# Two transformer layers with local and grouped-query attention and Strassen output projections

A Trainium2 kernel in Tile, and a series of changes to it. Each change is traced through the code, then its result is given.

The activations stay in SBUF as a high and a low float32r part, `HTh` and `HTl`, and projections take three matmuls per weight chunk on the tensor engine, as in `split3`. `mixer_a` and `mixer_b` run attention step by step: `mix` threads projection entries between the attention entries, and `post` and `later` delay evacuations, DMAs and head ends by counted pulses and steps. `dense_phase` calls `strassen_out`, which builds the output projection from weight sums that `weight_sums` prepared in the DRAM tiles `tD`, and then applies the gated `ple` part, with layer 0 also storing the rotary tables in `ropeD`. Tiles come from pools whose tags share a few slots, a slot changes hands when all accesses of its old tile are done, and tracked dependencies between engines and DMAs order reads after writes.

## The inputs

The reference program's inputs, by name, type and shape:

~~~text
x: float32 [1, 1024, 1024]
p: float32 [2, 1, 1024, 256]
norm_g: float32 [2, 1024]
a_w_in: float32 [1, 1024, 4096]
a_rpb: float32 [1, 16, 15, 31]
a_w_out: float32 [1, 1024, 1024]
b_w_in: float32 [1, 1024, 2560]
b_q_norm: float32 [1, 64]
b_k_norm: float32 [1, 64]
b_w_out: float32 [1, 1024, 1024]
ple_norm_g: float32 [2, 1024]
ple_w_gate: float32 [2, 1024, 1024]
ple_w_proj: float32 [2, 256, 1024]
final_norm_g: float32 [1024]
~~~

## The kernel

This version passes the check below. Parts that the changes do not touch are left out, as marked.

~~~python
import math
from contextlib import ExitStack
import numpy as np
import concourse.bass as bass
import concourse.tile as tile
from concourse import mybir
from concourse._compat import with_exitstack
from concourse.masks import make_identity
F32 = mybir.dt.float32
F32R = mybir.dt.float32r
BF16 = mybir.dt.bfloat16
I32 = mybir.dt.int32
AF = mybir.ActivationFunctionType
ALU = mybir.AluOpType
AX = mybir.AxisListType
PSUM = bass.MemoryType.PSUM
DRAM = bass.MemoryType.DRAM
NT = 8
KC = 8
D = 1024
HD = 64
NH = 16
EPS = 1e-6
BIG = 1e30
SEED = 0x5F3759DF - (1 << 22) - (1 << 31)
WSLOTS = 4
CA = (1.0, 0.5, 1.25, 1.0, 0.75)
CB = (1.25, 1.0, 2.0, 0.5, 1.0)
CN = (1.5, 0.0, 1.0, 1.0, 1.5)
DG, DR, DQ, DY, NP = 1, 2, 2, 1, 8
KT, KN = 2, 4
DO = (2, 3)
DD = ((3, 2), (3, 2))
DT = (5, 2)
FIN = (4, 4)
HOLD = 2
WARM = (8, 8)
THIRDS = {0: ((0, 1, 2), (0, 2, 1)), 1: ((0, 1, 2), (0, 1, 2))}
DP = 1
KD, KS = 3, 4
QD = (2, 5, 8)
QS_AT = 5
QO = (4, 6)
AGE, LAG = 3, 3
YS = (11, 11)
YLOAD_A, YLOAD_B = 0, 118
OPEN3 = 5
ULOAD = 5
TAGS_A = [("th", 512, 2), ("tb", 640, 2), None, ("G", 512, 3)]
TAGS_B = [("th", 512, 2)]
# ... lines 51 to 68 left out
UNIT = {n: i for i, n in enumerate(weight_units())}
def tokens(a):
    return a.reshape(16, 8, 8, -1).transpose(1, 0, 2, 3).reshape(8, 128, -1)
def untokens(a):
    return a.reshape(8, 16, 8, -1).transpose(1, 0, 2, 3).reshape(1024, -1)
def lay_out(inp):
    g = {k: np.asarray(v) for k, v in inp.items()}
    W = np.empty((len(UNIT), 128, 1024), np.float32)
# ... lines 77 to 124 left out
    def swap(v):
        return v.reshape(2, 2, 16)[:, ::-1].reshape(64)
# ... lines 127 to 134 left out
def trunk(ctx, tc, x, wts, rpb, gains, hgains, mask, rope, gain0, out):
    nc = tc.nc
    sync, act, dve, pool, pe = nc.sync, nc.scalar, nc.vector, nc.gpsimd, nc.tensor
    glob = ctx.enter_context(tc.tile_pool(name="glob", bufs=1))
    wp1 = ctx.enter_context(tc.tile_pool(name="wp1", bufs=WSLOTS))
    stg = ctx.enter_context(tc.tile_pool(name="stg", bufs=2))
    dram = ctx.enter_context(tc.tile_pool(name="dram", bufs=1, space=DRAM))
    ctx.enter_context(tc.manual_schedule())
    ident = glob.tile([128, 128], F32, name="ident")
    make_identity(nc, ident)
    HTh = glob.tile([128, NT, KC, 128], F32R, name="HTh")
    HTl = glob.tile([128, NT, KC, 128], F32R, name="HTl")
    xD = dram.tile([NT, 128, D], F32, name="xD")
    yD = [[dram.tile([NT, 128, 8, 128], F32, name=f"yD{l}{c}") for c in "hl"] for l in range(2)]
    tD = [{n: dram.tile([2, 128, 1024], F32, name=f"tD{l}{n}") for n in ("t1", "t2", "t3", "t4")} for l in range(2)]
    ppD = [dram.tile([NT, 128, D], F32, name=f"ppD{l}") for l in range(2)]
    def bcast(ap, offset, n, parts=128):
        return bass.AP(tensor=ap.tensor, offset=ap.offset + offset, ap=[[0, parts], [1, n]])
    class Weights:
        def __init__(self):
# ... lines 155 to 160 left out
            self.alloc = {1: lambda: [wp1.tile([128, 1024], F32R, name=f"w{c}1") for c in "hl"]}
# ... lines 162 to 170 left out
        def stage(self, force=False):
            if not force and self.clock - self.last < self.lag:
                return
            while self.staged < len(self.q) and self.staged < self.split + 2:
# ... lines 175 to 177 left out
                s = stg.tile([128, 1024], F32, name="wstage")
# ... lines 179 to 220 left out
    WQ = Weights()
# ... lines 222 to 254 left out
    class Later:
        def __init__(self):
            self.l = []
        def add(self, n, f):
            self.l.append([n, f])
        def tick(self):
            for e in list(self.l):
                e[0] -= 1
                if e[0] <= 0:
                    self.l.remove(e)
                    e[1]()
        def flush(self):
            for e in self.l:
                e[1]()
            self.l = []
    post = Later()
    def mm(ps, a, b, first, last):
        pe.matmul(ps, a, b, start=first, stop=last, skip_group_check=True)
    def split3(ps, ah, al, bh, bl, first, last):
        mm(ps, ah, bh, first, False)
        mm(ps, ah, bl, False, False)
        mm(ps, al, bh, False, last)
    def rsqrt_ops(dst, half, wk):
        n = dst.shape[1]
        hi = half.bitcast(I32)
# ... lines 280 to 289 left out
        return ops
    def rsqrt(dst, half, wk):
        for f in rsqrt_ops(dst, half, wk):
            f()
    def pulse():
        WQ.pump()
        post.tick()
    def mix(att, dense, lead=0, hold=0):
        for f, _ in dense[:lead]:
            f()
            pulse()
        kept = dense[len(dense) - hold:]
        dense = list(dense[lead:len(dense) - hold])
        total = sum(c for _, c in dense)
        span = sum(c for _, c in att)
        spent = done = 0.0
        for f, c in att:
            f()
            pulse()
            done += c
            while dense and spent < total * done / span - 1e-6:
                d, c = dense.pop(0)
                d()
                spent += c
        for f, _ in dense + kept:
            f()
            pulse()
    def chunks(n, size):
        return [(i, min(i + size, n)) for i in range(0, n, size)]
# ... lines 319 to 323 left out
            def f(k0=k0, k1=k1):
                if k0 == 0:
                    st["ps"] = alloc()
                wh, wl = WQ.get(key)
                rh = HTh[:, 4 * hf:4 * hf + 4]
                rl = HTl[:, 4 * hf:4 * hf + 4]
                for k in range(k0, k1):
                    c = slice(k * 128, (k + 1) * 128)
                    split3(st["ps"], wh[:, c], wl[:, c], rh[:, :, k, :], rl[:, :, k, :], k == 0, k == KC - 1)
                if k1 == KC:
                    if release:
                        WQ.done(*release)
                    evac(st["ps"])
# ... lines 337 to 345 left out
            def f(k0=k0, k1=k1):
                if k0 == 0:
                    st["ps"] = alloc()
                for n, i in enumerate(thirds[k0 // kstep] if thirds else ()):
                    for k in range(k0, k1):
                        wh, wl = WQ.get(keys[k // per])
                        c = slice((k % per) * ncol, (k % per + 1) * ncol)
                        a, b = ((HTh, wh), (HTh, wl), (HTl, wh))[i]
                        mm(st["ps"], a[:, t, k, :], b[:, c], n == 0 and k == 0, n == 2 and k == nk - 1)
                for k in range(k0, k1) if not thirds else ():
                    wh, wl = WQ.get(keys[k // per])
                    c = slice((k % per) * ncol, (k % per + 1) * ncol)
                    split3(st["ps"], HTh[:, t, k, :], HTl[:, t, k, :], wh[:, c], wl[:, c], k == 0, k == nk - 1)
                if k1 == nk:
                    if release:
                        WQ.done(*release)
                    evac(st["ps"])
            items.append((f, 3 * (ncol / 2.4 + 3) * (k1 - k0)))
        return items
    def load_gain(pl, i, bufs):
        gt = pl.tile([128, D], F32, name="gain", bufs=bufs)
        sync.dma_start(gt, bcast(gains, i * D, D))
        return gt
    def norm_r(sb, sq, t, n):
        wk = sb.tile([128, 8], F32, name="wkn", bufs=2)
        st = sb.tile([128, 4], F32, name="stn", bufs=3)
# ... lines 372 to 382 left out
    def to_ht(pt, t, xn, cs=(0, 1)):
        for c in cs:
            ps = pt.tile([128, 4, 128], F32, name="t")
# ... lines 386 to 389 left out
    def head_end(sb, h, hf, rs, Ops, ylive, layer, gg, talloc):
        pair = h // 2
        b = (h % 2) * 64
        if h % 2 == 0:
            Y = sb.tile([128, 512], F32, name="Y", bufs=2)
            rb = sb.tile([128, 512], F32, name="rb", bufs=2)
            r8 = sb.tile([128, 8], F32, name="r8", bufs=4)
# ... lines 397 to 401 left out
        def rows():
            r8T = sb.tile([128, 32], F32, name="r8T", bufs=2)
            dve.transpose(r8T.rearrange("p (a c) -> p a c", a=4), r8[:, None].to_broadcast([128, 4, 8]))
            rD = dram.tile([8, 128], F32, name="rD", bufs=4)
            for b in range(4):
                post.add(DD[layer][1], lambda b=b: sync.dma_start(rD[:, 32 * b:32 * b + 32], r8T[32 * b:32 * b + 8]))
            for i in range(2):
                post.add(DD[layer][1], lambda i=i: sync.dma_start(
                    rb[64 * i:64 * i + 64], bass.AP(tensor=rD.tensor, offset=rD.offset + 512 * i, ap=[[0, 64], [1, 512]])))
# ... lines 411 to 436 left out
        else:
            post.add(DO[layer], evac)
        if h % 2 == 0:
            return None
        G = gg.pop((pair, hf))
        del ylive[pair, hf]
        def fin_last():
            dve.tensor_tensor(Y, Y, G, ALU.mult)
            if "rb" not in tail:
                post.l = [e for e in post.l if e[1] is not across]
                across()
            dve.tensor_tensor(Y, Y, tail["rb"], ALU.mult)
            y3 = Y.rearrange("p (t c) -> p t c", t=4)
            ts = slice(4 * hf, 4 * hf + 4)
            act.activation(HTh[:, ts, 7, :], y3, AF.Copy)
            dve.tensor_tensor(HTl[:, ts, 7, :], y3, HTh[:, ts, 7, :], ALU.subtract)
        def fin():
            yhi, ylo = rb.bitcast(F32R), Y.bitcast(F32R)
            def store(c, src):
                sync.dma_start(yD[layer][c][4 * hf:4 * hf + 4, :, pair, :].rearrange("t p c -> p t c"),
                               src.rearrange("p (t c) -> p t c", t=4))
            def split():
                act.activation(yhi, Y, AF.Copy)
                dve.tensor_tensor(ylo, Y, yhi, ALU.subtract)
                post.add(2, lambda: (store(0, rb), store(1, Y)))
            pool.tensor_tensor(Y, Y, G, ALU.mult)
            pool.tensor_tensor(Y, Y, rb, ALU.mult)
            if pair < 4 and hf == 1:
                post.add(YS[layer] + 2, lambda: store(0, Y))
            else:
                post.add(YS[layer], split)
        return fin_last if pair == 7 else fin
    def gate_items(key, pair, hf, alloc, sb, gg):
        def evac(ps):
            th = sb.tile([128, 512], F32, name="th", bufs=2)
            G = sb.tile([128, 512], F32, name="G", bufs=3)
# ... lines 473 to 475 left out
            def fold():
                dve.scalar_tensor_tensor(G, th, 1.0, G, op0=ALU.add, op1=ALU.mult)
            post.add(DG, fold)
        return proj_T((key, pair), hf, alloc, evac, release=[(key, pair)] if hf else ())
    def pp_items(l, alloc, sb, tags, extra=None):
        items = []
        spare = {}
        for hf in range(2):
            for t in range(NT):
                def f(hf=hf, t=t):
                    ps = alloc()
                    wh, wl = WQ.get(("pp", l, hf))
                    for u in range(2):
                        ph, pl = WQ.get(("pt", l, u))
                        c = slice(u * 512, (u + 1) * 512)
                        s = slice(t * 128, (t + 1) * 128)
                        split3(ps, ph[:, s], pl[:, s], wh[:, c], wl[:, c], u == 0, u == 1)
                    if tags[t % len(tags)]:
                        tag, width, n = tags[t % len(tags)]
                        o = sb.tile([128, width], F32, name=tag, bufs=n)[:, :512]
                    else:
                        if not spare:
                            spare[0] = extra().bitcast(F32)
                        o = spare[0][:, (t // 4 % 2) * 512:(t // 4 % 2) * 512 + 512]
                    act.activation(o, ps, AF.Copy)
                    post.add(DP, lambda: sync.dma_start(ppD[l][t, :, hf * 512:(hf + 1) * 512], o))
                    if t == NT - 1:
                        WQ.done(("pp", l, hf))
                        if hf == 1:
                            WQ.done(("pt", l, 0), ("pt", l, 1))
                items.append((f, 1300.0))
        return items
    def weight_sums():
        jobs = []
        def quarter(l, hf, u):
            i = UNIT["out", l, hf, u]
            return wts[i:i + 2]
        def rows(a, i, n):
            return a.rearrange("u p c -> (u p) c")[i * 256 // n:(i + 1) * 256 // n]
        def copy(l, n, src):
            for i in range(4):
                jobs.append(lambda i=i: sync.dma_start(rows(tD[l][n], i, 4), rows(src, i, 4)))
        def plus(l, n, src):
            for i in range(4):
                jobs.append(lambda i=i: pool.dma_start(rows(tD[l][n], i, 4), rows(src, i, 4),
                                                       accum_op=ALU.add, max_dma_last_dim=4096))
        for l in range(2):
            b11, b21, b12, b22 = quarter(l, 0, 0), quarter(l, 0, 2), quarter(l, 1, 0), quarter(l, 1, 2)
            for n, src in (("t1", b11), ("t3", b22), ("t2", b22), ("t4", b21)):
                copy(l, n, src)
            for n, src in (("t1", b12), ("t3", b12), ("t2", tD[l]["t1"]), ("t4", tD[l]["t2"])):
                plus(l, n, src)
        return jobs
    def mixer_a():
        jobs = weight_sums()
        with ExitStack() as es:
            one = es.enter_context(tc.tile_pool(name="aone", bufs=1))
            pd = es.enter_context(tc.tile_pool(name="apd", bufs=2, space=PSUM))
            psS = es.enter_context(tc.tile_pool(name="aps", bufs=2, space=PSUM))
            psT = es.enter_context(tc.tile_pool(name="apt", bufs=2, space=PSUM))
            sb = es.enter_context(tc.tile_pool(name="asb", bufs=2))
            V = one.tile([128, NT, 4, 128], F32R, name="V")
            MK = one.tile([128, 5, 128], F32, name="MK")
            def dalloc():
                return pd.tile([128, 512], F32, name="d")
            def valloc():
                return pd.tile([128, 512], F32, name="d")[:, :256]
            gg, ylive = {}, {}
            QS, KA, KB, TB, RS, SP, OP, UT = {}, {}, {}, {}, {}, {}, {}, {}
# ... lines 545 to 552 left out
            def qk_evac(h, hf):
                def evac(ps):
                    if hf == 0:
                        QS[h] = qkp.tile([128, 1024], F32R, name="QS")
                        KA[h] = qkp.tile([128, 1024], F32R, name="KA")
                        KB[h] = qkp.tile([128, 1024], F32R, name="KB")
# ... lines 559 to 561 left out
                    raw = sb.tile([128, 512], F32, name="th", bufs=2)
# ... lines 563 to 583 left out
            def load_u(h):
                UT[h] = sb.tile([128, 16, 24], F32, name="u", bufs=1)
                sync.dma_start(UT[h], U2[h].rearrange("p (r c) -> p r c", r=16))
            def table(h):
                u = UT.pop(h)
                tb = sb.tile([128, 640], F32, name="tb").rearrange("p (k c) -> p k c", k=5)
                for k, c0 in ((0, 0), (1, 0), (2, 8), (3, 16), (4, 16)):
                    pool.tensor_tensor(tb[:, k].rearrange("p (r c) -> p r c", r=16),
                                       MK[:, k].rearrange("p (r c) -> p r c", r=16),
                                       u[:, :, c0:c0 + 8], ALU.subtract)
                TB[h] = tb
            def near(j):
                return max(j - 1, 0), min(j + 1, NT - 1)
            def f_S(h, j):
                k0, k1 = near(j)
                n = (k1 - k0 + 1) * 128
                ps = psS.tile([128, 512], F32, name="s")
# ... lines 601 to 604 left out
                if j == 0:
                    RS[h] = sb.tile([128, 8], F32, name="rs", bufs=3)
# ... lines 607 to 611 left out
                sp = sb.tile([128, 384], F32, name="sp", bufs=3)
                mn = sb.tile([128, 1], F32, name="mn", bufs=3)
# ... lines 614 to 617 left out
            def f_E(h, j):
                k0, k1 = near(j)
                n = (k1 - k0 + 1) * 128
                sp, mn = SP[h, j]
                act.activation(sp[:, :n], sp[:, :n], AF.Exp, bias=mn, scale=-1.0, accum_out=RS[h][:, j:j + 1])
            def f_T(h, j):
                k0, k1 = near(j)
                m = k1 - k0 + 1
                sp, _ = SP.pop((h, j))
                ps = psT.tile([128, 4, 128], F32, name="t")
                for i in range(m):
                    pe.transpose(ps[:, i], sp[:, i * 128:(i + 1) * 128], ident)
                f0 = k0 * 3 + (j - k0 + 1)
                sl = slice(f0, f0 + 2 * m - 1, 2)
                act.activation(PTh[:, sl], ps[:, :m], AF.Copy)
                dve.tensor_tensor(PTl[:, sl], ps[:, :m], PTh[:, sl], ALU.subtract)
            def talloc():
                return psT.tile([128, 4, 128], F32, name="t")
            def f_AV(h, kb):
                if kb == 0:
                    OP[h] = [None, None]
                j0, j1 = near(kb)
                for hf in range(2):
                    a, b = max(j0, 4 * hf), min(j1, 4 * hf + 3)
                    if a > b:
                        continue
                    first = OP[h][hf] is None
                    if first:
                        OP[h][hf] = psO.tile([128, 512], F32, name="o")
                    o = OP[h][hf][:, (a - 4 * hf) * 128:(b + 1 - 4 * hf) * 128]
                    s0 = kb * 3 + a - kb + 1
                    sl = slice(s0, s0 + b - a + 1)
                    last = kb == (4 if hf == 0 else 7)
                    mm(o, V[:, kb, h % 4], PTh[:, sl], first, False)
                    mm(o, V[:, kb, h % 4], PTl[:, sl], False, last)
                    if last:
                        fin = head_end(sb, h, hf, RS[h][:, 4 * hf:4 * hf + 4], OP[h][hf], ylive, 0, gg, talloc)
                        if fin:
                            later.add(FIN[0], fin)
            e2 = es.enter_context(ExitStack())
            ini = e2.enter_context(tc.tile_pool(name="ini", bufs=1))
            gp = e2.enter_context(tc.tile_pool(name="gp", bufs=1, space=PSUM))
            X = [ini.tile([128, D], F32, name=f"X{t}") for t in range(NT)]
            gT = ini.tile([128, 8], F32, name="gT")
            eps = ini.tile([128, 1], F32, name="eps")
            junk = ini.tile([128, D], BF16, name="junk")
            stat = one.tile([128, 3, 8], F32, name="stat")
            wk = one.tile([128, 27], F32, name="wki")
# ... lines 666 to 693 left out
            U = dram.tile([16, 8, 31, 24], F32, name="U")
# ... lines 695 to 707 left out
            gain = gp.tile([128, 1024], F32, name="gain")
            warm(gain, WARM[0])
            spread()
            warm(pd.tile([128, 512], F32, name="d"), WARM[1])
# ... lines 712 to 775 left out
            psO = es.enter_context(tc.tile_pool(name="apo", bufs=2, space=PSUM))
            qkp = es.enter_context(tc.tile_pool(name="qkp", bufs=2))
            ptp = es.enter_context(tc.tile_pool(name="ptp", bufs=1))
            PTh = ptp.tile([128, NT * 3, 128], F32R, name="PTh")
            PTl = ptp.tile([128, NT * 3, 128], F32R, name="PTl")
# ... lines 781 to 783 left out
            WQ.alloc[3] = lambda: [qkp.tile([128, 1024], F32R, name=n) for n in ("KA", "KB")]
# ... lines 785 to 796 left out
            for h in range(NH):
                att = []
                for j in range(NT):
                    n = h * NT + j
                    def head(h=h, j=j):
# ... lines 802 to 804 left out
                        if h >= 1 and j != 1 and jobs:
                            jobs.pop(0)()
                        if j == ULOAD and h + 2 < NH:
                            load_u(h + 2)
                    att.append((head, CA[0]))
                    att.append((lambda h=h, j=j: f_T(h, j), CA[1]))
                    if n + 1 < len(steps):
                        att.append((lambda n=n: f_E(*steps[n + 1]), CA[2]))
                    if n + 2 < len(steps):
                        att.append((lambda n=n: f_S(*steps[n + 2]), CA[3]))
                    if n >= 2:
                        att += av_and_v(*steps[n - 2])
                    if h == 15 and j >= YLOAD_A:
                        for t in ((j - YLOAD_A,) if j < NT - 1 else range(j - YLOAD_A, NT)):
# ... lines 819 to 824 left out
                if h < NH - 1:
                    dense += qk_items(h + 1)
                p = h // 2
                if h < 14:
                    dense += gate_items("ag", p, h % 2, dalloc, sb, gg)
                elif h == 14:
                    dense += gate_items("ag", 7, 0, dalloc, sb, gg) + gate_items("ag", 7, 1, dalloc, sb, gg)
                else:
                    dense += pp_items(0, dalloc, sb, TAGS_A, lambda: qkp.tile([128, 1024], F32R, name="QS"))
                mix(att, dense, 4 if h == 0 else 0, HOLD if h == NH - 1 else 0)
            post.flush()
            later.flush()
            WQ.cap[3] = 0
    def mixer_b(pend):
        with ExitStack() as es:
            qtp = es.enter_context(tc.tile_pool(name="qtp", bufs=3))
            vp = es.enter_context(tc.tile_pool(name="vp", bufs=3))
            kp = es.enter_context(tc.tile_pool(name="kp", bufs=3))
            one = es.enter_context(tc.tile_pool(name="bone", bufs=1))
            sb = es.enter_context(tc.tile_pool(name="bsb", bufs=2))
            pd = es.enter_context(tc.tile_pool(name="bpd", bufs=1, space=PSUM))
            psS = es.enter_context(tc.tile_pool(name="bps", bufs=2, space=PSUM))
            psT = es.enter_context(tc.tile_pool(name="bpt", bufs=2, space=PSUM))
            psO = es.enter_context(tc.tile_pool(name="bpo", bufs=1, space=PSUM))
            PTh = one.tile([128, NT, 256], F32R, name="PTh")
            PTl = one.tile([128, NT, 256], F32R, name="PTl")
            def dalloc():
                if pro[0]:
                    pro[1] += 1
                    if pro[1] % 2 == 0:
                        return psO.tile([128, 512], F32, name="o")
                return pd.tile([128, 512], F32, name="d")
            gg, ylive = {}, {}
            KA, KB, V, QT, QST, P, RS, OP = {}, {}, {}, {}, {}, {}, {}, {}
            later = Later()
            pro = [False, 0]
            def qalloc():
                pro[1] += 1
                if pro[0] and pro[1] % 2 == 0:
                    return psO.tile([128, 512], F32, name="o")[:, :256]
                return pd.tile([128, 512], F32, name="d")[:, :256]
            def rope_in(dst, raw, tab, eng):
                nh = raw.shape[1] // 64
                t2 = sb.tile([128, 256], F32, name="t2", bufs=1)[:, :nh * 64]
# ... lines 869 to 878 left out
            def load_tab(kind, t):
                tab = sb.tile([128, 2, 64], F32, name="tab", bufs=2)
                sync.dma_start(tab, ropeD[kind, t])
                return tab
            def sumsq(ps, nh, ss):
                t1 = sb.tile([128, 256], F32, name="t1", bufs=1)[:, :nh * 64]
# ... lines 885 to 888 left out
            def finish_norm(ss, tiles):
                wk = sb.tile([128, 96], F32, name="wk", bufs=1)
# ... lines 891 to 904 left out
            def q_items(g, eng):
# ... lines 906 to 908 left out
                for t in range(NT):
                    def evac(ps, t=t):
                        if t % 4 == 0:
                            QT[g, t // 4] = qtp.tile([128, 4, 256], F32, name="qt")
                        if t == 0:
                            st["ss"] = sb.tile([128, 32], F32, name="ss")
# ... lines 915 to 931 left out
            def k_stack(i, raw, hf):
                ps = psT.tile([128, 4, 128], F32, name="t")
# ... lines 934 to 936 left out
                kr = sb.tile([128, 512], F32, name="th")
# ... lines 938 to 951 left out
            def kv_items(i, eng):
                keys = [("bkv", i, 0), ("bkv", i, 1)]
                items = []
                st = {}
                for t in range(NT):
                    def evac(ps, t=t):
                        if t == 0:
                            st["raw"] = qtp.tile([128, NT, 128], F32, name="qt")
                            for j in range(2):
                                V[2 * i + j] = vp.tile([128, NT, 128], F32R, name="V")
                                KA[2 * i + j] = kp.tile([128, 1024], F32R, name="KA")
                                KB[2 * i + j] = kp.tile([128, 1024], F32R, name="KB")
                            st["ss"] = sb.tile([128, 32], F32, name="ss")[:, :16]
                        tab = st.pop("tab")
                        raw = st["raw"]
                        kv = sb.tile([128, 512], F32, name="th")[:, :256]
                        act.activation(kv, ps, AF.Copy)
                        red = sumsq(kv[:, :128], 2, st["ss"][:, 2 * t:2 * t + 2])
                        vs = []
                        for j in range(2):
                            v = V[2 * i + j][:, t]
                            c = kv[:, 128 + 64 * j:192 + 64 * j]
                            act.activation(v[:, :64], c, AF.Copy)
                            vs.append((v, c))
                        def rot():
                            red()
                            rope_in(raw[:, t], kv[:, :128], tab, eng)
                            for v, c in vs:
                                eng.tensor_tensor(v[:, 64:], c, v[:, :64], ALU.subtract)
                        post.add(DR, rot)
                        us = normed(t)
                        if us:
                            finish_norm(st["ss"][:, 2 * us[0]:2 * t + 2],
                                        [(raw[:, u], st["ss"][:, 2 * u:2 * u + 2]) for u in us])
                    def alloc(t=t):
                        st["tab"] = load_tab(1, t)
                        return qalloc()
                    items += proj_N(keys, t, 256, alloc, evac, release=keys if t == NT - 1 else ())
                for hf in range(2):
                    items.append((lambda hf=hf: k_stack(i, st["raw"], hf), 450.0))
                return items
            def q_stack(pair, hf):
                g = pair // 2
                ps = psT.tile([128, 4, 128], F32, name="t")
# ... lines 996 to 998 left out
                raw = sb.tile([128, 512], F32, name="th")
                act.activation(raw, ps.rearrange("p t c -> p (t c)"), AF.Copy)
                for j in range(2):
                    own, oth = slice(64 * j, 64 * j + 64), slice(64 - 64 * j, 128 - 64 * j)
                    qs = sb.tile([128, 512], F32R, name="QS", bufs=3)
# ... lines 1004 to 1011 left out
            WQ.alloc[3] = lambda: [kp.tile([128, 1024], F32R, name=n) for n in ("KA", "KB")]
            steps = [(2 * p + j, hf, t) for p in range(8) for hf in range(2) for j in range(2) for t in range(4)]
            def f_S(h, hf, t):
                g = h // 4
                ps = psS.tile([128, 1024], F32, name="s")
# ... lines 1017 to 1020 left out
                if t == 0:
                    RS[h, hf] = sb.tile([128, 4], F32, name="rs", bufs=3)
                mn = sb.tile([128, 1], F32, name="mn", bufs=3)
                dve.tensor_reduce(mn, ps, axis=AX.X, op=ALU.min)
                P[h, hf, t] = (ps, mn)
            def f_E(h, hf, t):
                ps, mn = P[h, hf, t]
                p = sb.tile([128, 1024], F32, name="P")
                act.activation(p, ps, AF.Exp, bias=mn, scale=-1.0, accum_out=RS[h, hf][:, t:t + 1])
                P[h, hf, t] = p
            def f_T(h, hf, t):
                p = P.pop((h, hf, t))
                c = slice((t % 2) * 128, (t % 2) * 128 + 128)
                for b in range(2):
                    ps = psT.tile([128, 4, 128], F32, name="t")
                    for i in range(4):
                        k = 4 * b + i
                        pe.transpose(ps[:, i], p[:, k * 128:(k + 1) * 128], ident)
                    ks = slice(4 * b, 4 * b + 4)
                    act.activation(PTh[:, ks, c], ps, AF.Copy)
                    dve.tensor_tensor(PTl[:, ks, c], ps, PTh[:, ks, c], ALU.subtract)
            def talloc():
                return psO.tile([128, 512], F32, name="o").rearrange("p (t c) -> p t c", t=4)
            def f_AV(h, hf, t):
                if t == 1:
                    OP[h, hf] = psO.tile([128, 512], F32, name="o")
                o = OP[h, hf][:, (t - 1) * 128:(t + 1) * 128]
                for k in range(NT):
                    mm(o, V[h // 4][:, k], PTh[:, k], t == 1 and k == 0, False)
                for k in range(NT):
                    mm(o, V[h // 4][:, k], PTl[:, k], False, t == 3 and k == NT - 1)
                if t == 3:
                    fin = head_end(sb, h, hf, RS[h, hf], OP.pop((h, hf)), ylive, 1, gg, talloc)
                    if fin:
                        later.add(FIN[1], fin)
# ... lines 1056 to 1060 left out
            pre += [glue(lambda: q_stack(0, 0))] + fill[:5]
            pre += [glue(lambda: f_S(*steps[0]))] + fill[5:6] + [glue(lambda: f_E(*steps[0]))] + fill[6:7]
            pre += [glue(lambda: f_S(*steps[1]))] + fill[7:]
            for i, d in enumerate(pre):
                if i >= 2 and i % 2 == 0 and pend:
                    to_ht(psT, *pend.pop(0))
                if not pend:
                    WQ.hold = ("ple", 1, 0, 0)
# ... lines 1069 to 1071 left out
            for g in range(4):
                att = []
                for n in range(32 * g, 32 * g + 32):
                    h, hf, t = steps[n]
                    av = n >= 2 and n % 2 == 0
                    w = CB if av else CN
                    def turn():
                        if WQ.gate:
                            WQ.gate = False
                        later.tick()
                    att.append((turn, w[0]))
                    if av:
                        att.append((lambda n=n: f_AV(*steps[n - 1]), w[1]))
                    te = [(lambda n=n: f_T(*steps[n]), w[2])]
                    if n + 1 < len(steps):
                        te.append((lambda n=n: f_E(*steps[n + 1]), w[3]))
                    if n % 2 == 0:
                        te.reverse()
                    att += te
                    if n + 2 < len(steps):
                        def scores(n=n):
                            f_S(*steps[n + 2])
                            WQ.gate = n % 2 == 1 if n < 112 else None
                        att.append((scores, w[4]))
                    m = n + QS_AT
                    if m % 8 == 0 and m < len(steps):
                        hn, fn, _ = steps[m]
                        att.append((lambda hn=hn, fn=fn: q_stack(hn // 2, fn), 0.0))
                    if YLOAD_B <= n < YLOAD_B + NT:
                        att.append((lambda t=n - YLOAD_B: load_y(1, t), 0.0))
                if g == 3:
                    att.append((lambda: f_AV(*steps[-1]), CB[1]))
                def gates(p):
                    return [i for hf in range(2) for i in gate_items("bg", p, hf, dalloc, sb, gg)]
                dense = []
                if g > 0:
                    dense += left
                if g < 3:
                    qi = q_items(g + 1, pool)
                    kv = kv_items(1, pool) if g == 1 else [None, None]
                    dense += kv[:-2] + qi[:KS] + [k for k in kv[-2:-1] if k] + qi[KS:8] + [k for k in kv[-1:] if k] + gates(2 * g + 1) + qi[8:]
                    left = gates(2 * g + 2)
                else:
                    WQ.cap[3] = 2
                    dense += gates(2 * g + 1) + pp_items(1, dalloc, sb, TAGS_B)
                mix(att, dense, hold=HOLD if g == 3 else 0)
            post.flush()
            later.flush()
            WQ.gate = None
            WQ.cap[3] = 0
    def strassen_out(l, X, ps_d, ps_t, early):
        xs = x if l == 0 else xD
        es = ExitStack()
        scr = es.enter_context(tc.tile_pool(name="scr", bufs=1))
        q11, q21 = [("out", l, 0, 0), ("out", l, 0, 1)], [("out", l, 0, 2), ("out", l, 0, 3)]
        q12, q22 = [("out", l, 1, 0), ("out", l, 1, 1)], [("out", l, 1, 2), ("out", l, 1, 3)]
        W = {"b11": [WQ.get(k) for k in q11], "b21": [WQ.get(k) for k in q21]}
        SM = [scr.tile([128, 1024], F32, name=f"sum{u}") for u in range(2)]
# ... lines 1130 to 1133 left out
        def fetch_raw(n, u):
            raw[u] = stg.tile([128, 1024], F32, name="wstage")
            sync.dma_start(raw[u], wts[UNIT[q22[u]]] if n == "b22" else tD[l][n][u])
        def halves(name, u, pid, src):
            def hi():
                W.setdefault(name, [None, None])[u] = WQ.alloc[pid]()
                act.activation(W[name][u][0], src(), AF.Copy)
            def lo():
                w = W[name][u]
                dve.tensor_tensor(w[1], src(), w[0], ALU.subtract)
            return hi, lo
        H = {(n, u): halves(n, u, pid, lambda n=n, u=u: SM[u] if n in ("t3", "t1") else raw[u])
             for n, pid in (("t3", 2), ("t2", 1), ("t4", 1), ("t1", 1), ("b22", 2)) for u in range(2)}
        def wh(n, u):
            H[n, u][0]()
        def wl(n, u):
            H[n, u][1]()
        def piece(name):
            return scr.tile([128, 4, 128], F32, name=name, bufs=4)
# ... lines 1153 to 1171 left out
        PLACE = {"s2": (S2, 4, 0), "s3": (S3, 0, 0), "s1": (S1, 0, 1), "q4": (S2, 4, 0)}
# ... lines 1173 to 1214 left out
        todo[2] += [lambda t=t: sync.dma_start(X[t], xs[t]) for t in range(4, 8)]
        def block(ps, t, c, wk, start):
            for k in range(4):
                wh, wl = W[wk][k // 2]
                cc = slice((k % 2) * 512, (k % 2) * 512 + 512)
                split3(ps, HTh[:, t, 4 * c + k, :], HTl[:, t, 4 * c + k, :], wh[:, cc], wl[:, cc],
                       start and k == 0, k == 3)
        def fold(t, c, ps, op):
            xt = X[t][:, 512 * c:512 * c + 512]
            if op is ALU.subtract:
                dve.tensor_tensor(xt, xt, ps, op)
            else:
                dve.tensor_tensor(xt, ps, xt, op)
        Y, P2 = [None] * 4, [None] * 4
        clock = [0]
        def pulse():
            for f in todo.pop(clock[0], ()):
                f()
            clock[0] += 1
        for m in range(4):
            Y[m] = ps_d.tile([128, 512], F32, name="d")
            block(Y[m], m, 0, "b11", True)
            P1[m] = scr.tile([128, 512], F32, name="P1", bufs=4)
            act.activation(P1[m], Y[m], AF.Copy)
            if m == 3:
                WQ.done(*q11)
            pulse()
        for m in range(4):
            P2[m] = ps_t.tile([128, 4, 128], F32, name="t").rearrange("p k c -> p (k c)")
            block(P2[m], m, 1, "b21", True)
            if m == 3:
                WQ.done(*q21)
            pulse()
        for wk, t0, c, xt0, xc, op in (("t2", 4, 0, 0, 1, ALU.subtract), ("t3", 0, 0, 4, 1, ALU.subtract),
                                       ("t4", 4, 1, 4, 0, ALU.add)):
            for m in range(4):
                block(Y[m], t0 + m, c, wk, False)
                fold(xt0 + m, xc, Y[m], op)
                if wk == "t4":
                    early(4, m)
# ... lines 1255 to 1257 left out
        for kind, m in ((5, 0), (5, 1), (3, 0), (5, 2), (3, 1), (5, 3), (3, 2), (3, 3)):
            if kind == 5:
                Y[m] = ps_d.tile([128, 512], F32, name="d")
# ... lines 1261 to 1266 left out
            if clock[0] == 21:
                es.close()
            if (kind, m) == (5, 3):
                WQ.live[1] -= 2
            if (kind, m) == (3, 3):
                WQ.live[2] -= 2
            yield kind, m
    def dense_phase(l):
        with ExitStack() as es:
            one = es.enter_context(tc.tile_pool(name="done", bufs=1))
            ps_d = es.enter_context(tc.tile_pool(name="dps", bufs=4, space=PSUM))
            ps_t = es.enter_context(tc.tile_pool(name="dpt", bufs=4, space=PSUM))
            wp2 = es.enter_context(tc.tile_pool(name=f"wp2{l}", bufs=2))
            X = [one.tile([128, D], F32, name=f"X{t}") for t in range(NT)]
            WQ.alloc[2] = lambda: [wp2.tile([128, 1024], F32R, name=f"w{c}2") for c in "hl"]
# ... lines 1282 to 1286 left out
            def alloc():
                return ps_d.tile([128, 512], F32, name="d")
            def xalloc():
                return sb.tile([128, D], F32, name="xn", bufs=4)
            def salloc():
                return stg.tile([128, D], F32, name="wstage")
# ... lines 1293 to 1297 left out
            junk = one.tile([128, D], BF16, name="junk")
            sa = one.tile([128, 2, 8], F32, name="sa")
# ... lines 1300 to 1304 left out
            def roots(m, k):
                sm = slice(2 * m, 2 * m + 2 * k)
                r = sb.tile([128, 4], F32, name="rn", bufs=4)[:, :2 * k]
                wk = sb.tile([128, 8], F32, name="wkn", bufs=2)
# ... lines 1309 to 1329 left out
            }
            def early(kind, m):
                if kind == 4:
                    square(4 + m, 0)
                if kind == 1 and m < 3:
                    square(m, 0)
                if kind == 1 and m == 3:
                    square(3, 0)
                    WQ.hold = ("ple", l, 1, 0)
                    WQ.stage(True)
            for n, (step, m) in enumerate(strassen_out(l, X, ps_d, ps_t, early)):
                if n == 0:
                    sb = es.enter_context(tc.tile_pool(name="dsb", bufs=2))
                    wp4 = es.enter_context(tc.tile_pool(name=f"wp4{l}", bufs=2))
                    WQ.alloc[4] = lambda: [wp4.tile([128, 1024], F32R, name=f"w{c}4") for c in "hl"]
# ... lines 1345 to 1354 left out
            for kind in ("ple",):
                final = l == 1
                sq = sb.tile([128, 2, NT], F32, name="sq")
                gt = g2
                for hf in range(2):
# ... lines 1360 to 1362 left out
                    PP = {}
                    seq = list(range(NT)) if hf else [0, 4, 1, 5, 2, 6, 3, 7]
                    def gated(t, ps, w):
                        xt = X[t][:, cs][:, w]
                        th = sb.tile([128, 512], F32, name="th")[:, w]
# ... lines 1368 to 1375 left out
                    def last_tile(t, xn):
                        s7 = sb.tile([128, 9], F32, name="s7", bufs=1)
# ... lines 1378 to 1413 left out
                    def load_pp(i):
                        if i < NT:
                            PP[seq[i]] = sb.tile([128, 512], F32, name="pp")
                            sync.dma_start(PP[seq[i]], ppD[l][seq[i], :, cs])
# ... lines 1418 to 1424 left out
                    for t, i in order:
# ... lines 1426 to 1440 left out
                        if l == 0 and hf == 0 and t == seq[-1]:
                            rope_stores = rope_tables(sb)
                        load_pp(seq.index(t) + 2)
                        if l == 0 and hf == 1 and t == 0:
                            rope_stores()
                        if hf == 1 and t == 0:
                            dve.tensor_scalar(sq[:, 0], sq[:, 0], 0.5 / D, 0.5 * EPS, op0=ALU.mult, op1=ALU.add)
                        if hf == 0:
                            act.activation(junk[:, cs], X[t][:, cs], AF.Square, accum_out=sq[:, 0, t:t + 1])
                            if final:
                                pool.tensor_tensor(X[t][:, cs], X[t][:, cs], gt[:, cs], ALU.mult)
                            continue
                        if final or t % 2 == 0:
                            grp = []
                        if l == 0:
                            sync.dma_start(xD[t], X[t])
                        xn = salloc() if l == 0 and t >= 6 else xalloc()
                        act.activation(xn[:, cs], X[t][:, cs], AF.Square, accum_out=sq[:, 1, t:t + 1])
# ... lines 1459 to 1464 left out
                        for i, (u, xn) in enumerate(grp):
                            if final:
                                low_half(pool, xn, X[u], r[:, i:i + 1])
                                high_half(xn, X[u], r[:, i:i + 1], gt)
                                sync.dma_start(out[u], xn)
                            else:
                                dve.scalar_tensor_tensor(xn, X[u], r[:, i:i + 1], gt, op0=ALU.mult, op1=ALU.mult)
# ... lines 1472 to 1474 left out
    def rope_tables(sb):
        hg = sb.tile([128, 512], F32, name="th")
        sync.dma_start(hg[:, :256], bcast(hgains, 0, 256))
        pool.tensor_scalar(hg[:, :128], hg[:, :128], -0.125, None, op0=ALU.mult)
        rt = sb.tile([128, 1024], F32, name="xn", bufs=4)
        sync.dma_start(rt.rearrange("p (i t d) -> p i t d", i=2, t=NT), rope)
        ros = []
        for kind in range(2):
            ro = sb.tile([128, 1024], F32, name="xn", bufs=4)
            for i in range(2):
                gb = hg[:, (2 * kind + i) * 64:(2 * kind + i + 1) * 64][:, None].to_broadcast([128, NT, 64])
                s = slice(i * 512, (i + 1) * 512)
                pool.tensor_tensor(ro[:, s].rearrange("p (t d) -> p t d", t=NT),
                                   rt[:, s].rearrange("p (t d) -> p t d", t=NT), gb, ALU.mult)
            ros.append(ro)
        def stores():
            for kind, ro in enumerate(ros):
                for i in range(2):
                    sync.dma_start(ropeD[kind, :, :, i].rearrange("t p d -> p t d"),
                                   ro[:, i * 512:(i + 1) * 512].rearrange("p (t d) -> p t d", t=NT))
        return stores
    U2 = dram.tile([16, 128, 384], F32, name="U2")
    ropeD = dram.tile([2, NT, 128, 2, 64], F32, name="ropeD")
# ... lines 1498 to 1501 left out
NAMES = ["x", "wts", "rpb", "gains", "hgains", "mask", "rope", "gain0"]
def kernel(**inputs):
# ... lines 1504 to 1507 left out
    aps = [nc.dram_tensor(f"in_{n}", arrays[n].shape, mybir.dt.from_np(arrays[n].dtype), kind="ExternalInput").ap()
           for n in NAMES]
    aps.append(nc.dram_tensor("out", (NT, 128, D), F32, kind="ExternalOutput").ap())
# ... lines 1511 to 1515 left out
~~~

## The check

Each version is built for the chip and then run in the instruction-level simulator with its race detector on. The run must end, and the outputs must be finite and agree with the reference within bounds. A version can fail by a data race (a PSUM bank conflict among them), a semaphore race, a deadlock, NaN or inf, wrong values, a read of memory that it has not written, or a refusal by the build. The simulator fills memory that was never written with NaN and refuses most reads of bytes that still belong to an earlier tile. Tile gives a tile its slot at its first write; tiles of one tag take their slots in the order in which the code first writes them, while other ready work may be reordered; a deadlock over slots is found when the kernel is built.

## Change 1, to the kernel above

~~~diff
--- before.py
+++ after.py
@@ -448,8 +448,16 @@
             dve.tensor_tensor(Y, Y, tail["rb"], ALU.mult)
             y3 = Y.rearrange("p (t c) -> p t c", t=4)
             ts = slice(4 * hf, 4 * hf + 4)
-            act.activation(HTh[:, ts, 7, :], y3, AF.Copy)
-            dve.tensor_tensor(HTl[:, ts, 7, :], y3, HTh[:, ts, 7, :], ALU.subtract)
+            def hi():
+                act.activation(HTh[:, ts, 7, :], y3, AF.Copy)
+            def lo():
+                dve.tensor_tensor(HTl[:, ts, 7, :], y3, HTh[:, ts, 7, :], ALU.subtract)
+            if hf == 0:
+                post.add(3, hi)
+                post.add(5, lo)
+            else:
+                hi()
+                lo()
         def fin():
             yhi, ylo = rb.bitcast(F32R), Y.bitcast(F32R)
             def store(c, src):
@@ -834,6 +842,7 @@
                 mix(att, dense, 4 if h == 0 else 0, HOLD if h == NH - 1 else 0)
             post.flush()
             later.flush()
+            post.flush()
             WQ.cap[3] = 0
     def mixer_b(pend):
         with ExitStack() as es:
@@ -1028,7 +1037,7 @@
                 p = sb.tile([128, 1024], F32, name="P")
                 act.activation(p, ps, AF.Exp, bias=mn, scale=-1.0, accum_out=RS[h, hf][:, t:t + 1])
                 P[h, hf, t] = p
-            def f_T(h, hf, t):
+            def f_T(h, hf, t, between=()):
                 p = P.pop((h, hf, t))
                 c = slice((t % 2) * 128, (t % 2) * 128 + 128)
                 for b in range(2):
@@ -1037,6 +1046,9 @@
                         k = 4 * b + i
                         pe.transpose(ps[:, i], p[:, k * 128:(k + 1) * 128], ident)
                     ks = slice(4 * b, 4 * b + 4)
+                    if b == 0:
+                        for d in between:
+                            d()
                     act.activation(PTh[:, ks, c], ps, AF.Copy)
                     dve.tensor_tensor(PTl[:, ks, c], ps, PTh[:, ks, c], ALU.subtract)
             def talloc():
@@ -1069,6 +1081,7 @@
                 d[0]()
                 pulse()
             pro[0] = False
+            between = []
             for g in range(4):
                 att = []
                 for n in range(32 * g, 32 * g + 32):
@@ -1117,6 +1130,7 @@
                 mix(att, dense, hold=HOLD if g == 3 else 0)
             post.flush()
             later.flush()
+            post.flush()
             WQ.gate = None
             WQ.cap[3] = 0
     def strassen_out(l, X, ps_d, ps_t, early):
@@ -1225,14 +1239,17 @@
                 dve.tensor_tensor(xt, xt, ps, op)
             else:
                 dve.tensor_tensor(xt, ps, xt, op)
-        Y, P2 = [None] * 4, [None] * 4
+        P2 = [None] * 4
         clock = [0]
         def pulse():
             for f in todo.pop(clock[0], ()):
                 f()
             clock[0] += 1
+        def banks():
+            new = [ps_d.tile([128, 512], F32, name="d") for _ in range(4)]
+            return new[2:] + new[:2]
+        Y = banks()
         for m in range(4):
-            Y[m] = ps_d.tile([128, 512], F32, name="d")
             block(Y[m], m, 0, "b11", True)
             P1[m] = scr.tile([128, 512], F32, name="P1", bufs=4)
             act.activation(P1[m], Y[m], AF.Copy)
@@ -1255,9 +1272,9 @@
                 pulse()
         WQ.live[1] += 2
         WQ.live[2] += 2
+        Y = banks()
         for kind, m in ((5, 0), (5, 1), (3, 0), (5, 2), (3, 1), (5, 3), (3, 2), (3, 3)):
             if kind == 5:
-                Y[m] = ps_d.tile([128, 512], F32, name="d")
                 block(Y[m], m, 1, "t1", True)
                 fold(4 + m, 1, Y[m], ALU.add)
             else:
~~~

The change defers the first half's `HTh` and `HTl` writes in `fin_last` through `post`, adds flushes, gives `f_T` an unused parameter, and creates the `Y` tiles of `strassen_out` four at a time through `banks`. Two things are to be checked: whether `hi` and `lo` run before `strassen_out` reads their chunk, and whether each new `Y` tile's first write finds a released `d` slot.

For `hf == 1`, `fin_last` calls `hi` and `lo` at once; for `hf == 0` they enter `post`. In `mixer_a`, `f_AV(15, 4)` follows `f_T(15, 5)` of step 125, `FIN[0]` is 4, and at most the ticks of steps 126 and 127 remain. So `later.flush()` runs this `fin_last`, and the added `post.flush()` runs `hi`, then `lo`, before `asb` closes. In `mixer_b`, `f_AV` of `steps[119]` comes at step 120 and `fin_last` at the turn of step 124; the third and fifth pulses from there fall inside the same group. Both writes are traced before `strassen_out` reads chunk 7, so its matmuls wait for them.

`dps` has four `d` slots, and the first `banks()` fills them at the `"b11"` blocks. The second `banks()` rebinds `Y`, so the `"t4"` folds are the last accesses of the old tiles. Each fold waits for earlier work: its own matmuls and the writes of its `X` tile. The new tiles are first written in the `kind == 5` blocks after those folds, and the order of the `tile()` calls gives out no slot.

Verdict: it passes the check.

Result: the version passed the check.

## Change 2, to the kernel above

~~~diff
--- before.py
+++ after.py
@@ -1439,10 +1439,8 @@
                         if i == 0:
                             continue
                         if l == 0 and hf == 0 and t == seq[-1]:
-                            rope_stores = rope_tables(sb)
+                            rope_tables(sb)
                         load_pp(seq.index(t) + 2)
-                        if l == 0 and hf == 1 and t == 0:
-                            rope_stores()
                         if hf == 1 and t == 0:
                             dve.tensor_scalar(sq[:, 0], sq[:, 0], 0.5 / D, 0.5 * EPS, op0=ALU.mult, op1=ALU.add)
                         if hf == 0:
~~~

The change still calls `rope_tables` but no longer keeps the function it returns or calls it in the second half. Two things are to be checked: whether the `xn` slots taken by `rt` and the two `ro` tiles are released for the tiles that follow, and whether `ropeD` has been written before `load_tab` reads it.

`rope_tables` takes three tiles of the tag `xn`, which has `bufs=4`: `rt` and one `ro` for each of two kinds. `rt` is last read by the `pool.tensor_tensor` products, and each `ro` is last touched by the two products that write it. Those products depend on the loads of `hg` and `rt`, issued earlier, so all three slots are released after them, and the `xn` tiles of the second half find their slots. This place holds.

The writes of `ropeD` stand in the inner function `stores`: two kinds by two halves, four `sync.dma_start` calls. `rope_tables` only defines and returns this function. The call site now drops the returned value, so the four DMAs are not issued.

In `mixer_b`, `load_tab` runs `sync.dma_start(tab, ropeD[kind, t])`. There is no store for this load to wait on, and the DRAM tile still holds the fill of memory that was never written. The whole source of this load is NaN.

Verdict: it produces NaN or inf.

Result: the version produced NaN or inf.

~~~text
NonfiniteError: ropeD_91 has 16384 nan elements, 100%
~~~

## Change 3, to the kernel above

~~~diff
--- before.py
+++ after.py
@@ -1028,7 +1028,7 @@
                 p = sb.tile([128, 1024], F32, name="P")
                 act.activation(p, ps, AF.Exp, bias=mn, scale=-1.0, accum_out=RS[h, hf][:, t:t + 1])
                 P[h, hf, t] = p
-            def f_T(h, hf, t):
+            def f_T(h, hf, t, between=()):
                 p = P.pop((h, hf, t))
                 c = slice((t % 2) * 128, (t % 2) * 128 + 128)
                 for b in range(2):
@@ -1037,6 +1037,9 @@
                         k = 4 * b + i
                         pe.transpose(ps[:, i], p[:, k * 128:(k + 1) * 128], ident)
                     ks = slice(4 * b, 4 * b + 4)
+                    if b == 0:
+                        for d in between:
+                            d()
                     act.activation(PTh[:, ks, c], ps, AF.Copy)
                     dve.tensor_tensor(PTl[:, ks, c], ps, PTh[:, ks, c], ALU.subtract)
             def talloc():
@@ -1069,6 +1072,7 @@
                 d[0]()
                 pulse()
             pro[0] = False
+            between = []
             for g in range(4):
                 att = []
                 for n in range(32 * g, 32 * g + 32):
@@ -1082,10 +1086,10 @@
                     att.append((turn, w[0]))
                     if av:
                         att.append((lambda n=n: f_AV(*steps[n - 1]), w[1]))
-                    te = [(lambda n=n: f_T(*steps[n]), w[2])]
+                    te = [(lambda n=n: f_T(*steps[n], between if n + 1 == len(steps) else ()), w[2])]
                     if n + 1 < len(steps):
                         te.append((lambda n=n: f_E(*steps[n + 1]), w[3]))
-                    if n % 2 == 0:
+                    if n % 2 == 0 and n > 0:
                         te.reverse()
                     att += te
                     if n + 2 < len(steps):
@@ -1111,9 +1115,13 @@
                     kv = kv_items(1, pool) if g == 1 else [None, None]
                     dense += kv[:-2] + qi[:KS] + [k for k in kv[-2:-1] if k] + qi[KS:8] + [k for k in kv[-1:] if k] + gates(2 * g + 1) + qi[8:]
                     left = gates(2 * g + 2)
+                    if g == 0:
+                        dense += left
+                        left = []
                 else:
                     WQ.cap[3] = 2
                     dense += gates(2 * g + 1) + pp_items(1, dalloc, sb, TAGS_B)
+                    between.append(dense.pop(-HOLD - 1)[0])
                 mix(att, dense, hold=HOLD if g == 3 else 0)
             post.flush()
             later.flush()
~~~

The change moves one projection item of `pp_items` into the last `f_T`, puts the first step's `f_T` before `f_E`, and issues the first group's `left` gates within that group. Two things are to be checked: whether every `G` tile's first write comes after the release of the slot it needs, and whether the moved item finds its weights and its `d` bank available.

Group 0 now makes the gate calls (1,0), (1,1), (2,0), (2,1). `G` has three slots, so (2,0) reuses that of (0,1), and (2,1) that of (1,0). Their last reads, in `fin`, come at the turns of steps 20 and 28: `f_AV` at 16 and 24 plus `FIN[1]` = 4. `mix` pops while `spent < total * done / span - 1e-6`, with a span of 171.25. A call is cut over `k0` and `k1`, so its closing entry is at most half a call of a total above four calls. The closing entry of (2,0) needs `done` above 107.0, that of (2,1) above 149.8. Steps 0 to 19 weigh 106.75 and steps 0 to 27 weigh 149.75, so both writes follow the reads. (1,1) takes the slot of (0,0), read at the turn of step 12; behind `qi[:8]`, half of the q entries, and at least one and a half calls, its closing entry needs `done` above 64.2, and steps 0 to 11 weigh 63.75.

`dense.pop(-HOLD - 1)` takes the entry with `hf` 1, `t` 5. Its `pp` and `pt` weights are released at `t == NT - 1`, an entry that `HOLD` keeps until `att` is finished. `pd` has one `d` slot, whose previous tile ends in an earlier `act.activation(o, ps, AF.Copy)` that waits for its own matmuls and for an `o` slot, which a store issued at an earlier pulse frees.

Verdict: it passes the check.

Result: the version passed the check.

## Change 4, on top of change 1

~~~diff
--- before.py
+++ after.py
@@ -1095,10 +1095,10 @@
                     att.append((turn, w[0]))
                     if av:
                         att.append((lambda n=n: f_AV(*steps[n - 1]), w[1]))
-                    te = [(lambda n=n: f_T(*steps[n]), w[2])]
+                    te = [(lambda n=n: f_T(*steps[n], between if n + 1 == len(steps) else ()), w[2])]
                     if n + 1 < len(steps):
                         te.append((lambda n=n: f_E(*steps[n + 1]), w[3]))
-                    if n % 2 == 0:
+                    if n % 2 == 0 and n > 0:
                         te.reverse()
                     att += te
                     if n + 2 < len(steps):
@@ -1124,9 +1124,13 @@
                     kv = kv_items(1, pool) if g == 1 else [None, None]
                     dense += kv[:-2] + qi[:KS] + [k for k in kv[-2:-1] if k] + qi[KS:8] + [k for k in kv[-1:] if k] + gates(2 * g + 1) + qi[8:]
                     left = gates(2 * g + 2)
+                    if g == 0:
+                        dense += left
+                        left = []
                 else:
                     WQ.cap[3] = 2
                     dense += gates(2 * g + 1) + pp_items(1, dalloc, sb, TAGS_B)
+                    between.append(dense.pop(-HOLD - 1)[0])
                 mix(att, dense, hold=HOLD if g == 3 else 0)
             post.flush()
             later.flush()
@@ -1456,10 +1460,8 @@
                         if i == 0:
                             continue
                         if l == 0 and hf == 0 and t == seq[-1]:
-                            rope_stores = rope_tables(sb)
+                            rope_tables(sb)
                         load_pp(seq.index(t) + 2)
-                        if l == 0 and hf == 1 and t == 0:
-                            rope_stores()
                         if hf == 1 and t == 0:
                             dve.tensor_scalar(sq[:, 0], sq[:, 0], 0.5 / D, 0.5 * EPS, op0=ALU.mult, op1=ALU.add)
                         if hf == 0:
@@ -1495,7 +1497,6 @@
         pool.tensor_scalar(hg[:, :128], hg[:, :128], -0.125, None, op0=ALU.mult)
         rt = sb.tile([128, 1024], F32, name="xn", bufs=4)
         sync.dma_start(rt.rearrange("p (i t d) -> p i t d", i=2, t=NT), rope)
-        ros = []
         for kind in range(2):
             ro = sb.tile([128, 1024], F32, name="xn", bufs=4)
             for i in range(2):
@@ -1503,13 +1504,9 @@
                 s = slice(i * 512, (i + 1) * 512)
                 pool.tensor_tensor(ro[:, s].rearrange("p (t d) -> p t d", t=NT),
                                    rt[:, s].rearrange("p (t d) -> p t d", t=NT), gb, ALU.mult)
-            ros.append(ro)
-        def stores():
-            for kind, ro in enumerate(ros):
-                for i in range(2):
-                    sync.dma_start(ropeD[kind, :, :, i].rearrange("t p d -> p t d"),
-                                   ro[:, i * 512:(i + 1) * 512].rearrange("p (t d) -> p t d", t=NT))
-        return stores
+            for i in range(2):
+                sync.dma_start(ropeD[kind, :, :, i].rearrange("t p d -> p t d"),
+                               ro[:, i * 512:(i + 1) * 512].rearrange("p (t d) -> p t d", t=NT))
     U2 = dram.tile([16, 128, 384], F32, name="U2")
     ropeD = dram.tile([2, NT, 128, 2, 64], F32, name="ropeD")
     mixer_a()
~~~

The change moves one `pp_items` entry into the last `f_T`, reorders the first step, issues the first `left` gates a group earlier, and stores `ropeD` inside `rope_tables`. Two things are to be checked: whether the `ropeD` stores follow the `ro` products without blocking the `sync` queue for good, and whether each `G` tile's first write follows the release of its slot.

`rope_tables` first issues the loads of `hg` and `rt` on `sync`, then two stores per kind. A store waits for the `pool.tensor_tensor` product that fills its part of `ro`. The Trainium skill's page "DMA: Bandwidth & Descriptors" puts such a wait on the issuing sequencer, so `sync` stalls there. The product needs `hg`, `rt` and a slot for `ro`: both loads stand ahead of the store, and `rt` with two `ro` takes three of four `xn` slots. Everything awaited is issued earlier, the stall ends, and `load_tab` in `mixer_b` is ordered behind the four stores.

Group 0 closes its list with the gates (2,0) and (2,1). With three `G` slots they follow (0,1) and (1,0), which `fin` last reads at the turns of steps 20 and 28. Counting a closing entry as half a call among four calls and the q entries, `mix` holds them at least until `done` passes 107.0 and 149.8 of 171.25. Steps 0 to 19 weigh 106.75, steps 0 to 27 weigh 149.75, so each first write comes after its slot's last reader. (1,1), in the slot of (0,0) read at turn 12, stands behind `qi[:8]`, half of the q entries, and one and a half calls: it needs `done` above 64.2, and steps 0 to 11 weigh 63.75.

Verdict: it passes the check.

Result: the version passed the check.

## Change 5, on top of change 1

~~~diff
--- before.py
+++ after.py
@@ -1095,10 +1095,10 @@
                     att.append((turn, w[0]))
                     if av:
                         att.append((lambda n=n: f_AV(*steps[n - 1]), w[1]))
-                    te = [(lambda n=n: f_T(*steps[n]), w[2])]
+                    te = [(lambda n=n: f_T(*steps[n], between if n + 1 == len(steps) else ()), w[2])]
                     if n + 1 < len(steps):
                         te.append((lambda n=n: f_E(*steps[n + 1]), w[3]))
-                    if n % 2 == 0:
+                    if n % 2 == 0 and n > 0:
                         te.reverse()
                     att += te
                     if n + 2 < len(steps):
@@ -1124,9 +1124,13 @@
                     kv = kv_items(1, pool) if g == 1 else [None, None]
                     dense += kv[:-2] + qi[:KS] + [k for k in kv[-2:-1] if k] + qi[KS:8] + [k for k in kv[-1:] if k] + gates(2 * g + 1) + qi[8:]
                     left = gates(2 * g + 2)
+                    if g == 0:
+                        dense += left
+                        left = []
                 else:
                     WQ.cap[3] = 2
                     dense += gates(2 * g + 1) + pp_items(1, dalloc, sb, TAGS_B)
+                    between.append(dense.pop(-HOLD - 1)[0])
                 mix(att, dense, hold=HOLD if g == 3 else 0)
             post.flush()
             later.flush()
~~~

The change runs one `pp_items` entry between the transposes and the copy of the last `f_T`, puts the first step's `f_T` before `f_E`, and issues the first `left` gates a group earlier. Two things are to be checked: whether the moved entry runs while its `pp` and `pt` weights are held, and whether each `G` tile's first write follows the release of its slot.

`pp_items` ends with eight entries of `hf` 1, so `dense.pop(-HOLD - 1)` removes the one with `t` 5, and `between` hands it to `f_T` at step 127. It uses `("pp", 1, 1)` and both `pt` keys. `WQ.done` for these stands in the entry with `t == NT - 1`, one of the two that `HOLD` keeps behind all of `att`, so the weights are still held. Its matmuls follow the four transposes on the tensor engine, and its copy to `o` precedes the copy to `PTh`; neither needs `PTh`, and the store that frees its `o` slot was issued at an earlier pulse, so no wait points backwards.

The gates (2,0) and (2,1) now end group 0's list. In three `G` slots they take over from (0,1) and (1,0). `f_AV` closes those at steps 16 and 24, and four ticks later, at turns 20 and 28, `fin` reads their `G`. With a closing entry of at most half a call out of four calls plus the q entries, `mix` pops them no earlier than when `done` exceeds 107.0 and 149.8. Steps 0 to 19 sum to 106.75 and steps 0 to 27 to 149.75, so both reads come first. (1,1), in the slot of (0,0) read at turn 12, stands behind `qi[:8]`, half of the q entries, and one and a half calls: it needs `done` above 64.2, against 63.75 for steps 0 to 11.

Verdict: it passes the check.

Result: the version passed the check.
